# Two-layer transformer trunk with top-k attention, causal convolution and gated branches

A Trainium2 kernel in Tile, and a series of changes to it. Each change is traced through the code, then its result is given.

Each of the two layers projects 256 tokens of width 2048 through weights streamed from HBM; `load_unit` fetches a `raw` tile, `high` and `low` split it on Scalar and Vector into two float32r parts, and TensorE adds three part products into PSUM. Attention, indexing, convolution and normalization are generators in `stages` and `pending`, advanced by `background` as the unit count grows, while convolution tap steps wait in `waiting` until `drain` or `flush` issues them. Most large SBUF work tiles share 13 `s8` buffers and a single long `yT` buffer. The gate and output products at the end of a layer go through `run`, which loads seven woven entries ahead and splits three ahead, with Vector and Sync kept in written order by `manual_schedule`. Elsewhere, apart from a `manual_schedule` near the start of a layer and explicit edges such as `issue_after`, Tile orders work by the tiles' reads and writes and by priorities.

## The inputs

The reference program's inputs, by name, type and shape:

~~~text
x: float32 [1, 256, 2048]
norm_w: float32 [2, 2048]
w_in: float32 [2, 2048, 18064]
conv_w: float32 [2, 31, 1, 1024]
conv_b: float32 [2, 1024]
conv_ln_w: float32 [2, 1024]
conv_ln_b: float32 [2, 1024]
w_a_out: float32 [2, 1024, 2048]
w_b_out: float32 [2, 1024, 2048]
w_c_out: float32 [2, 1024, 2048]
w_out: float32 [2, 2048, 2048]
final_norm_w: float32 [2048]
~~~

## The kernel

This version passes the check below. Parts that the changes do not touch are left out, as marked.

~~~python
from contextlib import ExitStack, contextmanager, nullcontext
from functools import partial
import concourse.bass as bass
import concourse.tile as tile
from concourse import mybir
from concourse._compat import with_exitstack
F32 = mybir.dt.float32
F32R = mybir.dt.float32r
AF = mybir.ActivationFunctionType
ALU = mybir.AluOpType
AX = mybir.AxisListType
P = 128
S = 256
NT = S // P
D = 2048
KD = D // P
CW = 1024
KC = CW // P
DEPTH = 2
NH = 8
NIH = 16
TOPK = 64
TAPS = 31
PRE = 2
TAP_GAP = 2
LATER = 10
URGENT = 10 ** 6
PAD = TAPS - 1
EPS = 1e-6
NEG = -1e30
TAKEN = -3e38
SCALE = float(128 ** -0.5)
WI_SCALE = float(16 ** -0.5 * 128 ** -0.5)
O_QA, O_KA, O_VA, O_ZA = 0, 1024, 1280, 1536
O_QI, O_KI, O_WI = 2560, 4608, 4736
O_UA, O_UG, O_ZB = 4752, 5776, 6800
O_QC, O_KC, O_VC, O_ZC, O_G = 7824, 8848, 9872, 10896, 11920
P_CW, P_CB, P_LW, P_LB, P_END = 0, 248, 256, 264, 272
C_NW, C_ID, C_ONE, C_CB, C_SM, C_UP, C_COS, C_SIN, C_PR = (
    0, 32, 160, 288, 544, 672, 800, 1056, 1312)
C_END = C_PR + DEPTH * P_END
@with_exitstack
def trunk(ctx: ExitStack, tc: tile.TileContext, x, w_in, xt, w_a, w_b, w_c, w_out,
          fnw, consts, out):
    nc = tc.nc
    uid = [0]
    def nm(s):
        uid[0] += 1
        return f"{s}_{uid[0]}"
    cp = ctx.enter_context(tc.tile_pool(name="consts", bufs=1))
    wp = ctx.enter_context(tc.tile_pool(name="weights", bufs=1))
    sp = ctx.enter_context(tc.tile_pool(name="slots", bufs=1))
    tp = ctx.enter_context(tc.tile_pool(name="temps", bufs=1))
    dp = ctx.enter_context(tc.tile_pool(name="scratch", bufs=1, space=bass.MemoryType.DRAM))
    ap = ctx.enter_context(tc.tile_pool(name="acc", bufs=2, space=bass.MemoryType.PSUM))
    last_banks = ctx.enter_context(ExitStack())
    mp = [None]
    def bank_pool(name, bufs):
        last_banks.close()
        mp[0] = last_banks.enter_context(tc.tile_pool(name=nm(name), bufs=bufs, space=bass.MemoryType.PSUM))
    bank_pool("mm", 2)
    cst = cp.tile([P, C_END], F32, name="cst")
    xin = x.rearrange("(t p) d -> p t d", p=P)
    first = [None]
    def queued():
        return tc.issue_after(first[0].ins) if first[0] is not None else nullcontext()
    LONG = -(-KC * (S + PAD) // P) * P
    x0n = sp.tile([P, LONG], F32, tag="yT", bufs=1, name="x0n")[:, :C_ID + S]
    idle = tp.tile([P, P], F32, tag="sc", bufs=2, name="idle")
    nc.vector.memset(idle, 0.0)
    eps = cp.tile([P, 1 + 24], F32, name="eps")[:, :1]
# ... lines 72 to 75 left out
    upper_r, ones_r = (cp.tile([P, P], F32R, name=n) for n in ("upper_r", "ones_r"))
    def heads(a, n):
        return a.unsqueeze(1).to_broadcast([a.shape[0], n, a.shape[-1]])
    smask2 = heads(cst[:, C_SM:C_SM + P], 2)
    cos1, sin1 = cst[:, C_COS:C_COS + S], cst[:, C_SIN:C_SIN + S]
    cos2, sin2 = heads(cos1, 2), heads(sin1, 2)
    def slot(dt=F32):
        return sp.tile([P, KC, S], dt, tag="s8", bufs=13, name=nm("s8"))
    def long_tile(name):
        return sp.tile([P, LONG], F32, tag="yT", bufs=1, name=nm(name))[:, :KC * (S + PAD)].rearrange("p (k t) -> p k t", k=KC)
    def long_slot():
        return long_tile("long")[:, :, :S]
    def big():
        return [slot(), slot()]
    def at(b, k):
        return b[k // KC][:, k % KC, :]
    def parts(n):
        return [slot(F32R).rearrange("p (k w) t -> p k w t", w=2) for _ in range(n // 4)]
    class Lazy(list):
        def __init__(self, n, make):
            super().__init__([None] * n)
            self.make = make
        def __getitem__(self, i):
            if super().__getitem__(i) is None:
                self[i] = self.make()
            return super().__getitem__(i)
    def part(b, i, k, n=1, ts=slice(0, S)):
        return b[k // 4][:, k % 4:k % 4 + n, i, ts]
    def hi(b, k, n=1, ts=slice(0, S)):
        return part(b, 0, k, n, ts)
    def lo(b, k, n=1, ts=slice(0, S)):
        return part(b, 1, k, n, ts)
    def split_at(b, k, n, src, ts=slice(0, S)):
        split(hi(b, k, n, ts), lo(b, k, n, ts), src)
    def mm_tile():
        return mp[0].tile([P, 1024], F32, tag="mm", name=nm("mm"))
    def acc_tile():
        return ap.tile([P, 2, 512], F32, tag="acc", name=nm("acc"))
    def t4():
        return tp.tile([P, 1024], F32, tag="t4", bufs=4, name=nm("t4"))
    def ev():
        return tp.tile([P, 512], F32, tag="ev", bufs=3, name=nm("ev"))
    def small(w=16, bufs=8):
        return tp.tile([P, w], F32, tag=f"sm{w}", bufs=bufs, name=nm("sm"))
    waiting = []
    count = [0]
    stages = []
    def advance(e):
        try:
            e[1] = count[0] + next(e[0])
        except StopIteration:
            stages.remove(e)
    pending = []
    @contextmanager
    def behind():
        with tc.high_priority(), tc.issue_after(newest_parts[0].ins), tc.issue_after(newest_parts[1].ins):
            yield
    def step_on(e):
        with behind():
            try:
                e[0] = count[0] + next(e[1])
            except StopIteration:
                pending.remove(e)
    tails = []
    def run_tails(now):
        while tails and tails[0][0] <= now:
            with behind():
                tails.pop(0)[1]()
    def settle():
        while pending:
            step_on(pending[0])
        run_tails(count[0] + 99)
    def background(mm):
        run_tails(count[0])
        while pending and pending[0][0] <= count[0]:
            step_on(pending[0])
        for e in stages[:2]:
            if e[1] <= count[0]:
                with tc.issue_after(mm.ins):
                    advance(e)
                break
    def start(gen):
        stages.append([gen, 0])
    def finish():
        while stages:
            advance(stages[0])
    due, gap = [0], [TAP_GAP]
    hold = [False]
    def drain(after):
        if waiting and not hold[0] and count[0] >= due[0]:
            due[0] = max(due[0] + gap[0], count[0])
            with tc.issue_after(after.ins):
                waiting.pop(0)()
    def flush():
        with tc.issue_after(newest_parts[1].ins):
            while waiting:
                waiting.pop(0)()
    newest = [None]
    newest_parts = [None, None]
    def load_unit(w, k0, kn, segs, dst=None):
        n = sum(c for _, c in segs)
        raw = wp.tile([P, kn, n], F32, tag="raw", bufs=5, name=nm("raw"))
        if dst is None:
            dst = (wp.tile([P, kn, n], F32R, tag=t, bufs=3, name=nm(t)) for t in ("wh", "wl"))
        count[0] += 1
        with tc.high_priority():
            o = 0
            for c0, c in segs:
                src = w[k0 * P:(k0 + kn) * P, c0:c0 + c].rearrange("(k p) c -> p k c", p=P)
                if count[0] == 1:
                    for k in range(kn):
                        nc.scalar.dma_start(raw[:, k, o:o + c], src[:, k, :])
                else:
                    with queued():
                        dma = nc.sync.dma_start(raw[:, :, o:o + c], src)
                    if count[0] <= 8:
                        first[0] = dma
                o += c
# ... lines 194 to 197 left out
    def high(u):
        with tc.high_priority():
            newest_parts[0] = nc.scalar.copy(u[1], u[0])
    def low(u):
        with tc.high_priority():
            newest_parts[1] = sub = nc.vector.tensor_sub(u[2], u[0], u[1].bitcast(F32))
        drain(sub)
# ... lines 205 to 209 left out
    def mult(o, lhsT, rhs, start, stop):
        newest[0] = nc.tensor.matmul(o, lhsT, rhs, start=start, stop=stop, skip_group_check=True)
        return newest[0]
# ... lines 213 to 229 left out
    def away(srcs, tmp, offset=None):
# ... lines 231 to 233 left out
        z = dp.tile([n, 4, 32, 4, k * 32], F32, tag=f"z{k}", bufs=4, name=nm("z"))
# ... lines 235 to 242 left out
    def back(z, y):
        nc.gpsimd.dma_start(y.rearrange("p (t a) k i -> p t (a k i)", a=4), z.rearrange("t b c a e -> (b c) t (a e)"))
    def turned(srcs, use, later=LATER, tmp=None, offset=None, least=None):
        n = len(srcs)
        if tmp is None:
            tmp = tp.tile([P, n * 512], F32, tag="zt", bufs=1, name=nm("zt"))
        c = srcs[0].shape[1]
        z = away([v.rearrange("p (k e) -> p k e", e=P) for v in srcs], tmp[:, :n * c], offset)
        def rest():
            y = tp.tile([P, n * 512], F32, tag="zy", bufs=1, name=nm("zy"))
# ... lines 253 to 258 left out
    def by_feature(y):
        return y.rearrange("p u k i -> p k u i")
    def blocks(v):
        return v.rearrange("p k (u i) -> p k u i", i=32)
    def chunk_F(w, c0, act, nk, use, later=LATER):
        turned(chunk_N(w, [(c0, 512)], act, nk), use, later)
# ... lines 265 to 269 left out
    def summed(acc):
# ... lines 271 to 274 left out
        return v, v3
    def chunk_first(act, units, accs=None, ks=(0, KD)):
        acc = accs or token_accs()
        for k0 in range(*ks, 2):
# ... lines 279 to 292 left out
    def opens(acc):
# ... lines 294 to 296 left out
        return True
    def token_products(accs, n, w_, act, k0, ku, nk, ts, banks=False):
        for i, j in ((0, 0), (1, 0), (0, 1)):
            for t, acc in zip(ts, accs):
# ... lines 301 to 305 left out
    def token_accs():
        acc = acc_tile()
        return [acc[:, t, :] for t in range(NT)]
    def chunk_N(w, segs, act, nk, ku=2, accs=None, ks=None, banks=False):
        n = sum(c for _, c in segs)
        if accs is None:
# ... lines 312 to 316 left out
    def weight_parts():
# ... lines 318 to 320 left out
        return [wp.tile([P, 2, 512], F32R, tag=t, bufs=3, name=nm(t)) for t in ("wh", "wl")]
    class Unit:
        size, before, early, more, now, after = 1, (), (), (), (), ()
        def __init__(self, load, products):
            self.load, self.products = load, products
    def plain(w, c0, act, k0, accs, nk, banks=False, ts=range(NT)):
        def products(u):
            return token_products(accs(), 512, u[1:], act, k0, 2, nk, ts, banks)
        def load():
            u = load_unit(w, k0, 2, [(c0, 512)], weight_parts())
            count[0] -= 1
            return u
        return Unit(load, products)
    def halves(tiles):
        return [v[:, i * 512:(i + 1) * 512] for v in tiles for i in range(2)]
    def quarters(v):
        v = v.rearrange("p (k a) t -> p k (a t)", a=2)
        return [v[:, i, :] for i in range(4)]
# ... lines 339 to 345 left out
    def seven(w, cols, act, sums, banks, keep, by_transfer, long=()):
        X, W, Z, Y = range(4)
        held = {}
        V, U2, U1, R5 = range(4)
        def combine(op, dst, a, b):
            dst, a, b = ({"b": banks, "k": keep}[n][0][i] for n, i in (dst, a, b))
            op(dst, a, b)
        def block(b, h):
            k, n = (int(i) - 1 for i in b)
            k = k * 4 + h * 2
            return w[k * P:(k + 2) * P, cols[n]:cols[n] + 512].rearrange("(k p) c -> p k c", p=P)
        def fetch(b):
            if b in long:
                v = sp.tile([P, LONG], F32, tag="yT", bufs=1, name=nm("long"))[:, :2048].rearrange("p (k c) -> p k c", k=4)
            else:
                v = slot().rearrange("p (k a) t -> p k (a t)", a=2)
            with tc.high_priority():
                for h in range(2):
                    held[b, h] = v[:, h * 2:h * 2 + 2, :]
                    nc.sync.dma_start(held[b, h], block(b, h))
        def add(h, to, b):
            nc.vector.tensor_add(held[to, h], held[to, h], held[b, h])
        def sub(h, b, a, k0, t, bank):
            ts = slice(t * P, (t + 1) * P)
            def load():
                if (b, h) not in held:
                    k, n = (int(i) - 1 for i in b)
                    u = load_unit(w, k * 4 + h * 2, 2, [(cols[n], 512)], weight_parts())
                    count[0] -= 1
                    held[b, h] = u[0]
                    return u
                return (held[b, h], *weight_parts())
            def products(u):
                for i, j in ((0, 0), (1, 0), (0, 1)):
                    for k in range(2):
                        mm = mult(banks[0][bank], part(a, i, k0 + h * 2 + k, 1, ts)[:, 0, :], u[1 + j][:, k, :],
                                  opens(banks[0][bank]), False)
                return mm
            u = Unit(load, products)
            u.size = 0.5
            return u
        def grow(h, to, b):
            nc.gpsimd.dma_start(held[to, h], block(b, h), accum_op=ALU.add)
# ... lines 389 to 408 left out
        return fetch, subs, lambda q, t: keep[0][extra[q, t]] if (q, t) in extra else None
    def run(units, tasks):
        tasks = list(tasks)
        got = {}
        def ahead(n):
            if n + 7 < len(units):
                for f in units[n + 7].before:
                    f()
                got[n + 7] = units[n + 7].load()
            with tc.high_priority():
                if 0 <= n + 4 < len(units):
                    for f in units[n + 4].early:
                        f()
            if 0 <= n + 3 < len(units):
                high(got[n + 3])
                low(got[n + 3])
                with tc.high_priority():
                    for f in units[n + 3].more:
                        f()
        for n in range(-7, 0):
            ahead(n)
        for n, u in enumerate(units):
            ahead(n)
            count[0] += u.size
            run_tails(count[0])
            mm = u.products(got.pop(n))
            with tc.high_priority():
                for f in u.now:
                    f()
                for f in u.after:
                    tasks.insert(0, f)
                if u.size == 1 and tasks:
                    tasks.pop(0)()
            background(mm)
        with tc.high_priority():
            for f in tasks:
                f()
# ... lines 446 to 458 left out
    def warm_sqrt():
        d = small(1)
        tc.keep_in_program_order(nc.scalar.activation(d, eps, AF.Sqrt))
# ... lines 462 to 469 left out
    def split(h, l, src):
        nc.scalar.copy(h, src)
        nc.vector.tensor_sub(l, src, h.bitcast(F32))
    def pair(n):
        return tuple(wp.tile([P, 1024], F32R, tag=t, bufs=1, name=nm(t))[:, :n] for t in ("ph", "pl"))
# ... lines 475 to 505 left out
    def sigmoid_of(y):
        sg = t4().rearrange("p (u k i) -> p u k i", k=4, i=32)
        nc.scalar.activation(sg, y, AF.Sigmoid)
        return sg
    def gate(c0, o, b, w, hx, done=None, more=2):
        def use(k, y):
            sg = sigmoid_of(y)
            yield 1
            while done is not None and done.count(k // 4) < NT:
                advance(stages[0])
            nc.vector.tensor_mul(y, y, sg)
            nc.vector.tensor_mul(y, y, blocks(o[:, k:k + 4, :]).rearrange("p k u i -> p u k i"))
            split(blocks(hi(b, k, 4)), blocks(lo(b, k, 4)), by_feature(y))
        for k in range(0, KC, 4):
            chunk_F(w, c0 + k * P, hx, KD, partial(use, k), LATER + more if k else LATER - 1)
    def tap_products(dst, yT, pr, j, q):
        for i in range(4):
            c = j * 4 + i
            wq, y = pr[:, P_CW + c * TAPS + q:P_CW + c * TAPS + q + 1], yT[:, c, q:q + S]
            if q:
                nc.scalar.activation(dst[:, i, :], y, AF.Copy, scale=wq)
            else:
                nc.scalar.activation(dst[:, i, :], y, AF.Identity, scale=wq, bias=pr[:, P_CB + c:P_CB + c + 1])
# ... lines 529 to 540 left out
    def late_split(b, k, src):
        h = hi(b, k, 4)
        nc.scalar.copy(h, src)
        tails.append([count[0] + 1, partial(nc.vector.tensor_sub, lo(b, k, 4), src, h.bitcast(F32))])
# ... lines 545 to 549 left out
    x1 = dp.tile([NT, P, D], F32, name="x1")
    def next_x():
        return Lazy(KD // KC, slot), Lazy(KD // 4, lambda: parts(4)[0])
    xn = next_x()
    def load_x(k, n=2):
        with tc.high_priority(offset=URGENT), queued():
            first[0] = nc.sync.dma_start(xn[0][k // KC][:, k % KC:k % KC + n, :], xt[:, C_ID + k * S:C_ID + (k + n) * S].rearrange("p (k t) -> p k t", t=S))
# ... lines 557 to 560 left out
    for layer in range(DEPTH):
# ... lines 562 to 568 left out
        rb = tp.tile([P, S], F32, tag="rb", bufs=1, name=nm("rb"))
        seg = [[(O_UG, 512)], [(O_UA, 512)]]
        with tc.manual_schedule(engines={nc.vector.engine}), ExitStack() as order:
# ... lines 572 to 581 left out
            def low_x(i):
                k = i * 2
                xs = xT[k // KC][:, k % KC:k % KC + 2, :]
                nc.vector.tensor_sub(lo(hx, k, 2), xs, hi(hx, k, 2).bitcast(F32))
# ... lines 586 to 611 left out
            def load(n=1):
                for _ in range(n):
                    if todo:
                        loaded.append(load_unit(w, *todo.pop(0)))
# ... lines 616 to 622 left out
            def advance_units(k0):
                load()
                convert()
                return next_unit(k0), None
            def next_unit(k0):
                _, wh, wl = ready.pop(0)
                return [(k0 + k, (wh[:, k, :], wl[:, k, :])) for k in range(wh.shape[1])]
            state = {}
            def x_at(k):
                return xT[k // KC][:, k % KC, :] if layer or k else x0n[:, C_ID:]
            def x_high(k):
                for j in range(k, k + 2):
                    nc.scalar.activation(hi(ux, j)[:, 0, :], x_at(j), AF.Copy, scale=nw[:, j:j + 1])
# ... lines 636 to 662 left out
            def step(k):
                x_high(k)
                high(loaded[0])
                x_low(k)
                low(loaded[0])
                ready.append(loaded.pop(0))
                for q in {4: (0,), 6: (2, 4), 8: (6,), 10: (8,), 12: (10, 12), 14: (14,)}.get(k, ()):
                    x_square(q)
# ... lines 671 to 735 left out
            else:
                order.close()
                ga, ua = both = token_accs(), token_accs()
                for c, *r_ in runs:
# ... lines 740 to 748 left out
        if layer == 0:
            last_x()
        yT = long_tile("yT")
        nc.vector.memset(yT[:, :, 0:PAD], 0.0)
        cv = slot()
        products = Lazy(1, slot)
        def taps(j, yT=yT, cv=cv, pr=pr, products=products):
            cs = cv[:, j * 4:j * 4 + 4, :]
            def home(q):
                return products[0][:, q % 2 * 4:q % 2 * 4 + 4, :] if q else cs
            def step(q):
                if q > 1:
                    with tc.high_priority():
                        nc.vector.tensor_add(cs, cs, home(q - 1))
                if q < TAPS:
                    tap_products(home(q), yT, pr, j, q)
            waiting.extend(partial(step, q) for q in range(TAPS + 1))
        def use_u(j, y, yT=yT):
            nc.scalar.copy(blocks(yT[:, j * 4:j * 4 + 4, PAD:]), by_feature(y))
            taps(j)
            yield 0
        with tc.high_priority():
            for t in range(NT):
                nc.vector.scalar_tensor_tensor(sgs[t], ua[t], state["r"][:, t:t + 1], sgs[t], op0=ALU.mult, op1=ALU.mult)
        turned(sgs, partial(use_u, 0))
        g = chunk_N(w, [(O_UG + 4 * P, 512)], hx, KD)
        sgs = [ev() for _ in range(NT)]
        with tc.high_priority():
            for t in range(NT):
                nc.scalar.activation(sgs[t], g[t], AF.Sigmoid)
        a = chunk_N(w, [(O_UA + 4 * P, 512)], hx, KD)
        with tc.high_priority():
            for t in range(NT):
                nc.vector.tensor_mul(sgs[t], a[t], sgs[t])
        turned(sgs, partial(use_u, 1))
        qi = [slot(F32R).rearrange("p a b -> p (a b)").rearrange("p (h t) -> p h t", t=P) for _ in range(2)]
        qi0 = slot().rearrange("p a b -> p (a b)")
        ks = slot(F32R)
        ki = [ks[:, i:i + 1, :] for i in range(2)]
        hold[0] = True
        indexed = []
        def use_i(h, e, y, qi=qi, qi0=qi0, indexed=indexed):
            nt = S - TOPK
            nc.vector.tensor_add(y[:, 4:6], y[:, 4:6], y[:, 6:8])
            for c0, u in ((TOPK, slice(0, 4)), (0, slice(4, 6))):
                ec = blocks(e[:, :, c0:c0 + (u.stop - u.start) * 32])
                nc.vector.tensor_add(ec, ec, by_feature(y[:, u]))
            s = t4()[:, :4 * nt].rearrange("p (k t) -> p k t", k=4)
            nc.scalar.copy(s[0:64], e[64:128])
            nc.scalar.copy(s[64:128], e[0:64])
            yield 1
            for v, c in ((e, cos1), (s, sin1)):
                nc.vector.tensor_mul(v, v, heads(c[:, TOPK:], 4))
            nc.vector.tensor_add(qi0[:, h * TOPK:(h + 4) * TOPK].rearrange("p (k t) -> p k t", k=4), e[:, :, :TOPK],
                                 s[:, :, :TOPK])
            nc.vector.tensor_add(e[:, :, TOPK:], e[:, :, TOPK:], s[:, :, TOPK:])
            split(*(v[:, h:h + 4, :] for v in qi), e[:, :, TOPK:])
            indexed.append(h)
        hq = slot(F32R).rearrange("p a (b t) -> p (a b) t", t=P)
        for v in range(KD // 4):
            nc.scalar.copy(hq[:, v * 4:v * 4 + 4, :].rearrange("p k (w t) -> p k w t", w=2), hx[v][:, :, :, TOPK:P])
        kiT = tp.tile([P, S], F32, tag="rb", bufs=1, name=nm("kiT")).unsqueeze(1)
        va = [sp.tile([P, NT, 2 * P], F32R, tag=v, bufs=1, name=nm(v)) for v in ("vah", "val")]
        wi = small(NIH, 2)
        wi2 = tp.tile([P, NIH // 2], F32, tag="wi2", bufs=1, name=nm("wi2"))
        def use_ki(y, ki=ki, kiT=kiT):
            yield from rope_F(kiT, y)
            split(*ki, kiT)
# ... lines 817 to 852 left out
        kaT = sp.tile([P, 2, S], F32, tag="kaT", bufs=1, name=nm("kaT"))
# ... lines 854 to 864 left out
        def index_first(qi0=qi0, kiT=kiT, wi2=wi2, bias=bias, indexed=indexed):
            while len(indexed) < NIH // 4:
                yield 1
            cb = cst[:, C_CB + P:C_CB + S]
            sc = tp.tile([P, S], F32, tag="sc", bufs=2, name=nm("sc"))[:, :P]
            bs = tp.tile([P, S], F32, tag="bias", bufs=2, name=nm("bias"))
            ps = mm_tile()
            for i in range(NIH // 2):
                nc.tensor.matmul(ps[:, i * P:(i + 1) * P], qi0[:, i * P:(i + 1) * P], kiT[:, 0, :P],
                                 start=True, stop=True)
            rl = t4()
            nc.scalar.activation(rl, ps, AF.Relu)
            for i in range(NIH // 2):
                r_ = rl[:, i * P:(i + 1) * P]
                if i == 0:
                    nc.vector.tensor_scalar(sc, r_, wi2[:, :1], None, op0=ALU.mult)
                else:
                    nc.vector.scalar_tensor_tensor(sc, r_, wi2[:, i:i + 1], sc, op0=ALU.mult, op1=ALU.add)
            yield 4
            up = slice(TOPK, P)
            nc.scalar.copy(bs[up, :P], sc[:TOPK, :])
            nc.vector.tensor_add(sc[up, :], sc[up, :], bs[up, :P])
            nc.vector.tensor_add(sc[up, :], sc[up, :], cb[up, :])
            choose(sc[up, :], bs[up, :P], cb[up, :], up)
            nc.vector.tensor_copy(bs[:TOPK, :P], cb[:TOPK, :])
            bias[0] = bs
        def index(qi=qi, ki=ki, wi=wi, bias=bias, indexed=indexed):
            while len(indexed) < NIH // 4:
                yield 1
            cb = cst[:, C_CB:C_CB + S]
            sc = tp.tile([P, S], F32, tag="sc", bufs=2, name=nm("sc"))
            bs = tp.tile([P, S], F32, tag="bias", bufs=2, name=nm("bias"))
            for g in range(NIH // 4):
                ps = mm_tile()
                for q in range(4):
                    hd = g * 4 + q
                    for n, (i, j) in enumerate(((0, 0), (0, 1), (1, 0))):
                        nc.tensor.matmul(ps[:, q * S:(q + 1) * S], qi[i][:, hd, :], ki[j][:, 0, :],
                                         start=n == 0, stop=n == 2)
                rl = t4()
                nc.scalar.activation(rl, ps, AF.Relu)
                for q in range(4):
                    hd = g * 4 + q
                    nc.vector.scalar_tensor_tensor(sc, rl[:, q * S:(q + 1) * S], wi[:, hd:hd + 1],
                                                   cb if hd == 0 else sc, op0=ALU.mult, op1=ALU.add)
                yield 2
            choose(sc, bs, cb, slice(0, P))
            bias[1] = bs
        start(index_first())
        start(index())
        hold[0] = False
        gap[0] = 3
        qaT = slot()
        roped = {}
        def use_a(h, y, qaT=qaT, roped=roped):
            yield from rope_F(qaT[:, h:h + 4, :], y)
            roped[h] = count[0]
        for h in range(0, NH, 4):
            chunk_F(w, O_QA + h * P, hx, KD, partial(use_a, h), LATER if h else LATER - 1)
        qcT = slot()
        def use_q(h, y, qcT=qcT):
            nc.scalar.mul(blocks(qcT[:, h:h + 4, :]), by_feature(y), SCALE)
            yield 0
        chunk_F(w, O_QC, hx, KD, partial(use_q, 0))
        finish()
        attended = []
        def attend(t, cs, qaT=qaT, roped=roped, kaT=kaT, qk=qk, va=va, bias=bias, attended=attended):
            n = (t + 1) * P
            nh = 4 * len(cs)
            blks = [(ci, s) for ci in range(len(cs)) for s in range(t + 1)]
            while True:
                wait = roped.get(cs[-1] * 4, count[0]) + (3 if t else 12) - count[0]
                if wait <= 0:
                    break
# ... lines 939 to 947 left out
            for q in range(nh):
# ... lines 949 to 953 left out
                else:
                    nc.tensor.matmul(ps[:, q * n:(q + 1) * n], qaT[:, c * 4 + q % 4, ts_], kaT[:, c, :n],
                                     start=True, stop=True)
            lg = t4()
            l3 = lg.rearrange("p (h s) -> p h s", h=nh)
            nc.vector.scalar_tensor_tensor(l3, ps.rearrange("p (h s) -> p h s", h=nh), SCALE,
                                           heads(bias[t][:, :n], nh), op0=ALU.mult, op1=ALU.add)
            mx, sm = small(nh), small(nh)
            nc.vector.tensor_reduce(mx, l3, op=ALU.max, axis=AX.X, negate=True)
            for q in range(nh):
                nc.scalar.activation(l3[:, q, :], l3[:, q, :], AF.Exp, bias=mx[:, q:q + 1],
# ... lines 965 to 972 left out
            yield 7
            ph, pl = pair(1024)
            with behind():
                for b in range(2):
                    split(*(v[:, b * 512:(b + 1) * 512].rearrange("p (q a i) -> p q a i", q=4, a=4) for v in (ph, pl)),
                          by_feature(y[:, b * 4:b * 4 + 4]))
            yield 5
            po = mm_tile()
            for b, (ci, s) in enumerate(blks):
                cols = slice(cs[ci] * P, (cs[ci] + 1) * P)
                for i, (u, v) in enumerate(((va[0], ph), (va[0], pl), (va[1], ph))):
                    nc.tensor.matmul(po[:, ci * 512:(ci + 1) * 512], u[:, s, cols], v[:, b * 512:(b + 1) * 512],
                                     start=s == 0 and i == 0, stop=s == t and i == 2)
            for ci, c in enumerate(cs):
                nc.scalar.copy(qaT[:, c * 4:c * 4 + 4, ts_],
                               po[:, ci * 512:(ci + 1) * 512].rearrange("p (h t) -> p h t", h=4))
                attended.append(c)
        for job in ((1, (0,)), (0, (0, 1)), (1, (1,))):
            start(attend(*job))
        chunk_F(w, O_QC + 4 * P, hx, KD, partial(use_q, 4))
        kcT = slot()
        def use_k(h, y, kcT=kcT):
            nc.scalar.copy(blocks(kcT[:, h:h + 4, :]), by_feature(y))
            yield 0
        for h in range(0, NH, 4):
            chunk_F(w, O_KC + h * P, hx, KD, partial(use_k, h))
        gap[0] = 2
        ga = parts(KC)
        gate(O_ZA, qaT, ga, w, hx, attended)
        vc = slot()
        vcr = vc.rearrange("p a b -> p (a b)").rearrange("p (t f) -> p t f", t=NT)
        for j in range(2):
            a = chunk_N(w, [(O_VC + j * 512, 512)], hx, KD)
            for t in range(NT):
                with tc.high_priority():
                    nc.scalar.copy(vcr[:, t, j * 512:(j + 1) * 512], a[t])
        finish()
        settle()
        def diag(b):
            return (b[:, :512].rearrange("p (h t) -> p h t", h=2)[:, :, 0:P],
                    b[:, 512:768].rearrange("p (h t) -> p h t", h=2))
        stuck = []
        def stick(h0, stuck=stuck, qcT=qcT, kcT=kcT, vcr=vcr, diag=diag):
            kp = [sp.tile([P, NT, 2 * P], F32R, tag=v, bufs=1, name=nm(v)).rearrange("p a (b t) -> p (a b) t", t=P)
# ... lines 1017 to 1021 left out
            yield 2
            pss = [mm_tile() for _ in range(2)]
            for h in range(4):
                for n, (i, j) in enumerate(((0, 0), (0, 1), (1, 0))):
# ... lines 1026 to 1066 left out
            vp = [sp.tile([P, NT, 2 * P], F32R, tag=v, bufs=1, name=nm(v)).rearrange("p a b -> p (a b)")
# ... lines 1068 to 1075 left out
            for q in range(4):
                for n, (i, j) in enumerate(((0, 0), (0, 1), (1, 0))):
                    nc.tensor.matmul(po[:, q * S:(q + 1) * S], vp[i][:, q * P:(q + 1) * P],
                                     wp_[j][:, q * S:(q + 1) * S], start=q % 2 == 0 and n == 0, stop=False,
                                     skip_group_check=True)
            for q in range(4):
                lb, o = pairs[q // 2][1], q % 2
                nc.tensor.matmul(po[:, q * S + P:(q + 1) * S], vcr[:, 1, (h0 + q) * P:(h0 + q + 1) * P],
                                 lb[:, 512 + o * P:512 + (o + 1) * P], start=False, stop=True, skip_group_check=True)
            nc.scalar.copy(qcT[:, h0:h0 + 4, :], po.rearrange("p (h t) -> p h t", h=4))
            stuck.extend([h0 // 4] * NT)
            yield 1
        def sticks(stick=stick):
            for h0 in range(0, NH, 4):
                yield from stick(h0)
        start(sticks())
# ... lines 1092 to 1094 left out
            nc.vector.scalar_tensor_tensor(l, v, 1.0 / CW, h.bitcast(F32), op0=ALU.mult, op1=ALU.subtract)
            return h, l
        def summed_parts(ps, vs):
            for i, v in enumerate(vs):
                nc.tensor.matmul(ps, ones_r, v, start=i == 0, stop=i == 1)
        normed = []
        def conv_norm(cv=cv, pr=pr, normed=normed, stuck=stuck):
            while len(stuck) < NH // 4 * NT:
                yield 1
            def folded(dst, a, b):
                n = a.shape[-1]
                nc.vector.tensor_add(dst[:, :n], a, b)
                while n > S:
                    n //= 2
                    nc.vector.tensor_add(dst[:, :n], dst[:, :n], dst[:, n:2 * n])
                return dst[:, :S]
            flat = cv.rearrange("p c t -> p (c t)")
            vs = mean_parts(folded(t4(), flat[:, :1024], flat[:, 1024:]))
            yield 3
            ps = mm_tile()
            summed_parts(ps[:, :S], vs)
            sqs = []
            for i in range(2):
                cs = cv[:, i * 4:i * 4 + 4, :]
                nc.vector.tensor_sub(cs, cs, heads(ps[:, :S], 4))
                sqs.append(t4())
                nc.scalar.activation(sqs[i].rearrange("p (c t) -> p c t", c=4), cs, AF.Square)
            vs = mean_parts(folded(sqs[0], *sqs))
            yield 6
            ps = mm_tile()
            summed_parts(ps[:, :S], vs)
            r = rsqrt_mean(ps[:, :S], 1, t4())
            for i in range(2):
                cs = cv[:, i * 4:i * 4 + 4, :]
                nc.vector.tensor_mul(cs, cs, heads(r, 4))
                sg = t4()
                for c in range(4):
                    cc = i * 4 + c
                    lw, lb = pr[:, P_LW + cc:P_LW + cc + 1], pr[:, P_LB + cc:P_LB + cc + 1]
                    nc.scalar.activation(sg[:, c * S:(c + 1) * S], cs[:, c, :], AF.Sigmoid, bias=lb, scale=lw)
                    nc.scalar.activation(cs[:, c, :], cs[:, c, :], AF.Identity, bias=lb, scale=lw)
                nc.vector.tensor_mul(cs, cs, sg.rearrange("p (c t) -> p c t", c=4))
                normed.extend([i] * NT)
# ... lines 1138 to 1152 left out
        def merge(b, j, t, y, sg):
            dst = mg[j // 2][:, j % 2, t, :]
            if b == 0:
                nc.vector.tensor_mul(dst, y[t], sg[t])
            else:
                nc.vector.tensor_mul(sg[t], y[t], sg[t])
                nc.vector.tensor_add(dst, dst, sg[t])
        for j in range(4):
            if j == 3:
                gc = parts(KC)
                gate(O_ZC, qcT, gc, w, hx, stuck)
                flush()
                start(conv_norm())
                gb = Lazy(KC // 4, lambda: parts(4)[0])
                gate(O_ZB, cv, gb, w, hx, normed, more=-1)
            g = chunk_N(w, [(O_G + j * 512, 512)], hx, KD)
            sg = [ev() for _ in range(NT)]
            with tc.high_priority():
                for t in range(NT):
                    nc.scalar.activation(sg[t], g[t], AF.Sigmoid)
            if j == 0:
                settle()
            y = chunk_N(w_a[layer], [(j * 512, 512)], ga, KC)
            with tc.high_priority():
                for t in range(NT):
                    merge(0, j, t, y, sg)
        finish()
        hs, v = parts(KC), long_slot()
        for i in (0, 4):
            nc.vector.tensor_add(v[:, i:i + 4, :], hi(hx, i, 4).bitcast(F32), lo(hx, i, 4).bitcast(F32))
        list(forms(v))
        for i in (4, 0):
            split_at(hs, i, 4, v[:, i:i + 4, :])
        def banks():
            return Lazy(1, lambda: [mp[0].tile([P, 512], F32, tag="bk", name=nm("bk")) for _ in range(4)])
        units, woven, fetches = [], [], []
        for b, j in ((2, 0), (2, 2), (1, 0), (1, 2)):
            og, act, wb = O_G + b * D, (gb, gc)[b - 1], (w_b, w_c)[b - 1][layer]
            g_banks, kept = banks(), Lazy(1, lambda: halves([t4(), t4()]))
            fetch, subs, share = seven(w, (og + (j + 1) * 512, og + j * 512), hx, hs, g_banks, kept, ("12", "21"),
                                       ("22",) if b == 2 else ())
            base = len(units)
            woven += [(base + (2.5 + 0.75 * n if b == 1 else 4.7 + 0.68 * n), u) for n, u in enumerate(subs)]
            ys, gs = [], []
            for q in (1, 0):
                def g(q=q, g_banks=g_banks):
                    return g_banks[0][q * 2:q * 2 + 2]
                def sg(q=q, kept=kept):
                    return kept[0][q * 2:q * 2 + 2]
                def gates(b, c, q, g, sg, share):
                    for t in range(NT):
                        v, to = g()[t], sg()[t]
                        if share(q, t) is not None:
                            nc.vector.tensor_add(to, v, share(q, t))
                            v = to
                        nc.scalar.activation(to, v, AF.Sigmoid)
                    if b == 1 and c == 3:
                        warm_sqrt()
                def close(b, c, t, y, sg):
                    merge(b, c, t, y[0], sg())
                    if b == 1 and t == NT - 1:
                        turned([mg[c // 2][:, c % 2, t, :] for t in range(NT)], partial(use_m, c), LATER - (3, 1, -1, 3)[c],
                               t4() if c % 2 else None)
                c, y = j + 1 - q, Lazy(1, token_accs)
                gs += [plain(w, og + c * 512, hx, k, g, KD, True) for k in range(KC, KD, 2)]
                ys.append([plain(wb, c * 512, act, k, partial(y.__getitem__, 0), KC) for k in range(0, KC, 2)])
                gs[-1].now = [partial(gates, b, c, q, g, sg, share)]
                gs[-1].after = [partial(close, b, c, t, y, sg) for t in reversed(range(NT))]
            if j == 0:
                ys = [[*ys[0][:2], *ys[1][:2]], [*ys[0][2:], *ys[1][2:]]]
                if b == 1:
                    ys[0][-1].now = [settle]
            m = 4 + b
            units += ys[0] + ys[1] + gs[4:m] + gs[:4] + gs[m:]
            fetches.append((fetch, (base - 2, base + 1) if b == 1 else (base + 4, base + 6)))
        last = layer == DEPTH - 1
        ssq = small(8).rearrange("p (t j) -> p t j", t=NT)
        if last:
            xfr = Lazy(NT, lambda: slot().rearrange("p a b -> p (a b)"))
            fw = Lazy(1, lambda: slot().rearrange("p a b -> p (a b)"))
        else:
            xn = next_x()
# ... lines 1235 to 1266 left out
        def ask(q):
            xcs[q] = residual(q * 512, 512)
# ... lines 1269 to 1284 left out
        def stretch(q, *ks):
            return [plain(wo, q * 512, mx, k, partial(accs, q), KD, q in (p0, p0 + 1)) for k in ks]
# ... lines 1287 to 1291 left out
        if last:
            units += (stretch(2, 0, 2, 4, 6) + stretch(3, 0, 2, 4, 6) + stretch(2, 8, 10) + stretch(1, 8, 10)
                      + closing(2, 12, 14) + closing(0, 8, 10, 12, 14) + closing(1, 12, 14))
            units[base + 10].before = [*units[base + 10].before, lambda: nc.sync.dma_start(fw[0], fnw.partition_broadcast(P))]
            woven += [(base + 1.2 + 0.9 * n, u) for n, u in enumerate(subs)]
        else:
            units += (stretch(0, 0, 2, 4, 6) + stretch(1, 0, 2, 4, 6) + stretch(0, 8, 10) + stretch(1, 8, 10)
                      + closing(0, 12, 14) + closing(1, 12, 14) + closing(2, 8, 10, 12, 14) + closing(3, 8, 10, 12, 14))
            woven += [(base + 1.5 + 1.2 * n, u) for n, u in enumerate(subs)]
        for fetch, at in (*fetches, (fetch, (base - 1, base + 1))):
            for n, b in zip(at, ("11", "22")):
                units[n].before = [*units[n].before, partial(fetch, b)]
        woven = sorted([*enumerate(units), *woven], key=lambda e: e[0])
        bank_pool("banks", 4)
        with tc.manual_schedule(engines={nc.vector.engine, nc.sync.engine}):
            run([u for _, u in woven], [])
        bank_pool("mm", 2)
        if not last:
            continue
        known, half = small(2), small(2)
        with tc.high_priority(offset=URGENT):
            nc.vector.reduce_sum(known, ssq[:, :, :3], axis=AX.X)
            nc.vector.tensor_scalar(half, known, -0.5 / D, -0.5 * EPS, op0=ALU.mult, op1=ALU.add)
# ... lines 1315 to 1318 left out
        with tc.high_priority():
            nc.vector.tensor_add(xc[:, 0, :], acc[3][0], xc[:, 0, :])
        oh, ol = ([slot(F32R).rearrange("p (k a) t -> p k (a t)", a=2) for _ in range(2)] for _ in range(2))
        for k0 in range(0, KC, 2):
            ks = slice(k0 % 4, k0 % 4 + 2)
            unit(w_out[layer], KC + k0, 2, [(c0, n)], dst=(oh[k0 // 4][:, ks, :], ol[k0 // 4][:, ks, :]))
        for t in range(NT):
            m, r, b = (small(1) for _ in range(3))
            kn, hf, ss = known[:, t:t + 1], half[:, t:t + 1], ssq[:, t, 3:4]
            if t < NT - 1:
                for h in range(2):
                    token_products([accs[t]], n, (oh[h], ol[h]), mx, KC + h * 4, 4, KD, [t], True)
                emit_x(xc, [accs[t]], 3, c0, [t])
            else:
# ... lines 1333 to 1383 left out
def kernel(x, norm_w, w_in, conv_w, conv_b, conv_ln_w, conv_ln_b, w_a_out, w_b_out, w_c_out, w_out,
# ... lines 1385 to 1388 left out
    def col(a, k):
        return np.asarray(a).reshape(DEPTH, k, P).transpose(2, 0, 1)
# ... lines 1391 to 1401 left out
    for name, a in ins.items():
        a = np.ascontiguousarray(a)
        arrays[f"in_{name}_dram"] = a
        args.append(nc.dram_tensor(f"in_{name}_dram", a.shape, mybir.dt.from_np(a.dtype), kind="ExternalInput").ap())
    args.append(nc.dram_tensor("out_0_dram", (S, D), F32, kind="ExternalOutput").ap())
# ... lines 1407 to 1411 left out
~~~

## The check

Each version is built for the chip and then run in the instruction-level simulator with its race detector on. The run must end, and the outputs must be finite and agree with the reference within bounds. A version can fail by a data race (a PSUM bank conflict among them), a semaphore race, a deadlock, NaN or inf, wrong values, a read of memory that it has not written, or a refusal by the build. The simulator fills memory that was never written with NaN and refuses most reads of bytes that still belong to an earlier tile. Tile gives a tile its slot at its first write; tiles of one tag take their slots in the order in which the code first writes them, while other ready work may be reordered; a deadlock over slots is found when the kernel is built.

## Change 1, to the kernel above

~~~diff
--- before.py
+++ after.py
@@ -355,10 +355,7 @@
             k = k * 4 + h * 2
             return w[k * P:(k + 2) * P, cols[n]:cols[n] + 512].rearrange("(k p) c -> p k c", p=P)
         def fetch(b):
-            if b in long:
-                v = sp.tile([P, LONG], F32, tag="yT", bufs=1, name=nm("long"))[:, :2048].rearrange("p (k c) -> p k c", k=4)
-            else:
-                v = slot().rearrange("p (k a) t -> p k (a t)", a=2)
+            v = slot().rearrange("p (k a) t -> p k (a t)", a=2)
             with tc.high_priority():
                 for h in range(2):
                     held[b, h] = v[:, h * 2:h * 2 + 2, :]
@@ -757,11 +754,10 @@
             def home(q):
                 return products[0][:, q % 2 * 4:q % 2 * 4 + 4, :] if q else cs
             def step(q):
-                if q > 1:
-                    with tc.high_priority():
-                        nc.vector.tensor_add(cs, cs, home(q - 1))
                 if q < TAPS:
                     tap_products(home(q), yT, pr, j, q)
+                if q > 1:
+                    nc.vector.tensor_add(cs, cs, home(q - 1))
             waiting.extend(partial(step, q) for q in range(TAPS + 1))
         def use_u(j, y, yT=yT):
             nc.scalar.copy(blocks(yT[:, j * 4:j * 4 + 4, PAD:]), by_feature(y))
@@ -785,7 +781,6 @@
         qi0 = slot().rearrange("p a b -> p (a b)")
         ks = slot(F32R)
         ki = [ks[:, i:i + 1, :] for i in range(2)]
-        hold[0] = True
         indexed = []
         def use_i(h, e, y, qi=qi, qi0=qi0, indexed=indexed):
             nt = S - TOPK
~~~

The change has `fetch` take every block from `slot()`, puts `tap_products` before the `tensor_add` in `step` at ordinary priority, and no longer sets `hold[0]` to True. Two things are to be checked: whether the 13 `s8` buffers can hold block "22" beside every tile still alive then, and whether each half of `products[0]` is added into `cs` before `tap_products` rewrites it.

In the `b == 2` passes `hx` keeps four `s8` buffers (`KD // 4`), and `hs`, `gb`, `gc` and `mg` two each: `gc` is being read, `gb` is kept for `b == 1`, and `mg` collects the merges. That makes 12. Block "11", fetched before unit `base + 4`, is the thirteenth. Block "22", fetched before unit `base + 6`, now asks `slot()` for a fourteenth.

Its DMA stands on `nc.sync`, which `manual_schedule` keeps in written order together with `nc.vector`. The `raw` load of unit 6 is written behind it and waits. The `low` of unit 6 waits for that load, and every later `low` waits behind it on Vector. Only subs 0 and 1, at 4.7 and 5.38, stand before unit 6; the later subs that still need "11" never get their `wl`. So "11" keeps its buffer, "22" never receives one, and Sync never moves.

In the taps, step q writes half `q % 2`, whose earlier content `home(q - 2)` was added in step q - 1, so that order is right. The build stops at the `fetch` DMA.

Verdict: it deadlocks.

Result: the version deadlocked.

~~~text
DeadlockException: Deadlock detected!
Tile s8_1023_5948 (needed by I-5949, InstDMACopy from kernel.py::362) is waiting for a slot of tag 's8' of pool 'slots' (bufs=13); all of that tag's slots are held by s8_1010_5907, s8_1022_5945, s8_3_87, s8_4_88, s8_5_89, s8_658_4040, s8_659_4041, s8_6_90, s8_813_4894, s8_814_4895, s8_966_5731, s8_993_5871, s8_994_5872.
If the tiles on a line above must be live at the same time, raise bufs= for their tag or give some of them another tag.
  line 1402, in kernel: with tile.TileContext(nc) as tc:
~~~

## Change 2, to the kernel above

This one passes the check and is taken as given; some later changes start from it.

~~~diff
--- before.py
+++ after.py
@@ -43,22 +43,13 @@
 def trunk(ctx: ExitStack, tc: tile.TileContext, x, w_in, xt, w_a, w_b, w_c, w_out,
           fnw, consts, out):
     nc = tc.nc
-    uid = [0]
-    def nm(s):
-        uid[0] += 1
-        return f"{s}_{uid[0]}"
     cp = ctx.enter_context(tc.tile_pool(name="consts", bufs=1))
     wp = ctx.enter_context(tc.tile_pool(name="weights", bufs=1))
     sp = ctx.enter_context(tc.tile_pool(name="slots", bufs=1))
     tp = ctx.enter_context(tc.tile_pool(name="temps", bufs=1))
     dp = ctx.enter_context(tc.tile_pool(name="scratch", bufs=1, space=bass.MemoryType.DRAM))
     ap = ctx.enter_context(tc.tile_pool(name="acc", bufs=2, space=bass.MemoryType.PSUM))
-    last_banks = ctx.enter_context(ExitStack())
-    mp = [None]
-    def bank_pool(name, bufs):
-        last_banks.close()
-        mp[0] = last_banks.enter_context(tc.tile_pool(name=nm(name), bufs=bufs, space=bass.MemoryType.PSUM))
-    bank_pool("mm", 2)
+    mp = ctx.enter_context(tc.tile_pool(name="mm", bufs=2, space=bass.MemoryType.PSUM))
     cst = cp.tile([P, C_END], F32, name="cst")
     xin = x.rearrange("(t p) d -> p t d", p=P)
     first = [None]
@@ -79,6 +70,10 @@
     smask2 = heads(cst[:, C_SM:C_SM + P], 2)
     cos1, sin1 = cst[:, C_COS:C_COS + S], cst[:, C_SIN:C_SIN + S]
     cos2, sin2 = heads(cos1, 2), heads(sin1, 2)
+    uid = [0]
+    def nm(s):
+        uid[0] += 1
+        return f"{s}_{uid[0]}"
     def slot(dt=F32):
         return sp.tile([P, KC, S], dt, tag="s8", bufs=13, name=nm("s8"))
     def long_tile(name):
@@ -108,7 +103,7 @@
     def split_at(b, k, n, src, ts=slice(0, S)):
         split(hi(b, k, n, ts), lo(b, k, n, ts), src)
     def mm_tile():
-        return mp[0].tile([P, 1024], F32, tag="mm", name=nm("mm"))
+        return mp.tile([P, 1024], F32, tag="mm", name=nm("mm"))
     def acc_tile():
         return ap.tile([P, 2, 512], F32, tag="acc", name=nm("acc"))
     def t4():
@@ -159,11 +154,11 @@
     def finish():
         while stages:
             advance(stages[0])
-    due, gap = [0], [TAP_GAP]
+    due = [0]
     hold = [False]
     def drain(after):
         if waiting and not hold[0] and count[0] >= due[0]:
-            due[0] = max(due[0] + gap[0], count[0])
+            due[0] = count[0] + TAP_GAP
             with tc.issue_after(after.ins):
                 waiting.pop(0)()
     def flush():
@@ -913,7 +908,6 @@
         start(index_first())
         start(index())
         hold[0] = False
-        gap[0] = 3
         qaT = slot()
         roped = {}
         def use_a(h, y, qaT=qaT, roped=roped):
@@ -976,7 +970,7 @@
                 for b in range(2):
                     split(*(v[:, b * 512:(b + 1) * 512].rearrange("p (q a i) -> p q a i", q=4, a=4) for v in (ph, pl)),
                           by_feature(y[:, b * 4:b * 4 + 4]))
-            yield 5
+            yield 3
             po = mm_tile()
             for b, (ci, s) in enumerate(blks):
                 cols = slice(cs[ci] * P, (cs[ci] + 1) * P)
@@ -996,7 +990,6 @@
             yield 0
         for h in range(0, NH, 4):
             chunk_F(w, O_KC + h * P, hx, KD, partial(use_k, h))
-        gap[0] = 2
         ga = parts(KC)
         gate(O_ZA, qaT, ga, w, hx, attended)
         vc = slot()
@@ -1098,9 +1091,7 @@
             for i, v in enumerate(vs):
                 nc.tensor.matmul(ps, ones_r, v, start=i == 0, stop=i == 1)
         normed = []
-        def conv_norm(cv=cv, pr=pr, normed=normed, stuck=stuck):
-            while len(stuck) < NH // 4 * NT:
-                yield 1
+        def conv_norm(cv=cv, pr=pr, normed=normed):
             def folded(dst, a, b):
                 n = a.shape[-1]
                 nc.vector.tensor_add(dst[:, :n], a, b)
@@ -1176,7 +1167,6 @@
             with tc.high_priority():
                 for t in range(NT):
                     merge(0, j, t, y, sg)
-        finish()
         hs, v = parts(KC), long_slot()
         for i in (0, 4):
             nc.vector.tensor_add(v[:, i:i + 4, :], hi(hx, i, 4).bitcast(F32), lo(hx, i, 4).bitcast(F32))
@@ -1184,7 +1174,7 @@
         for i in (4, 0):
             split_at(hs, i, 4, v[:, i:i + 4, :])
         def banks():
-            return Lazy(1, lambda: [mp[0].tile([P, 512], F32, tag="bk", name=nm("bk")) for _ in range(4)])
+            return Lazy(1, lambda: halves([mm_tile(), mm_tile()]))
         units, woven, fetches = [], [], []
         for b, j in ((2, 0), (2, 2), (1, 0), (1, 2)):
             og, act, wb = O_G + b * D, (gb, gc)[b - 1], (w_b, w_c)[b - 1][layer]
@@ -1192,7 +1182,7 @@
             fetch, subs, share = seven(w, (og + (j + 1) * 512, og + j * 512), hx, hs, g_banks, kept, ("12", "21"),
                                        ("22",) if b == 2 else ())
             base = len(units)
-            woven += [(base + (2.5 + 0.75 * n if b == 1 else 4.7 + 0.68 * n), u) for n, u in enumerate(subs)]
+            woven += [(base + 2.5 + 0.75 * n, u) for n, u in enumerate(subs)]
             ys, gs = [], []
             for q in (1, 0):
                 def g(q=q, g_banks=g_banks):
@@ -1222,9 +1212,8 @@
                 ys = [[*ys[0][:2], *ys[1][:2]], [*ys[0][2:], *ys[1][2:]]]
                 if b == 1:
                     ys[0][-1].now = [settle]
-            m = 4 + b
-            units += ys[0] + ys[1] + gs[4:m] + gs[:4] + gs[m:]
-            fetches.append((fetch, (base - 2, base + 1) if b == 1 else (base + 4, base + 6)))
+            units += ys[0] + ys[1] + gs[4:5] + gs[:4] + gs[5:]
+            fetches.append((fetch, (base - 2, base + 1) if base else (2, 4)))
         last = layer == DEPTH - 1
         ssq = small(8).rearrange("p (t j) -> p t j", t=NT)
         if last:
@@ -1302,10 +1291,8 @@
             for n, b in zip(at, ("11", "22")):
                 units[n].before = [*units[n].before, partial(fetch, b)]
         woven = sorted([*enumerate(units), *woven], key=lambda e: e[0])
-        bank_pool("banks", 4)
         with tc.manual_schedule(engines={nc.vector.engine, nc.sync.engine}):
             run([u for _, u in woven], [])
-        bank_pool("mm", 2)
         if not last:
             continue
         known, half = small(2), small(2)
~~~

## Change 3, on top of change 2

~~~diff
--- before.py
+++ after.py
@@ -350,10 +350,7 @@
             k = k * 4 + h * 2
             return w[k * P:(k + 2) * P, cols[n]:cols[n] + 512].rearrange("(k p) c -> p k c", p=P)
         def fetch(b):
-            if b in long:
-                v = sp.tile([P, LONG], F32, tag="yT", bufs=1, name=nm("long"))[:, :2048].rearrange("p (k c) -> p k c", k=4)
-            else:
-                v = slot().rearrange("p (k a) t -> p k (a t)", a=2)
+            v = slot().rearrange("p (k a) t -> p k (a t)", a=2)
             with tc.high_priority():
                 for h in range(2):
                     held[b, h] = v[:, h * 2:h * 2 + 2, :]
~~~

The change removes the `long` branch of `fetch`, so that every fetched block, "22" of the `b == 2` passes included, takes its tile from `slot()`. Two things are to be checked: whether the 13 `s8` buffers cover both fetched blocks while `gb`, `gc`, `hx`, `hs` and `mg` are alive, and whether work queued behind that fetch on `nc.sync` is not needed to free its slot.

With the branch gone, the argument `long` has no effect, and "22" of both `b == 2` passes takes an `s8` buffer in place of the `yT` one. Four buffers belong to `hx`, two each to `hs`, `gc` and `mg`, and one to `gb[0]`: 11. The first pass fetches "11" before unit 2 and "22" before unit 4, both in `ahead` calls with negative n, which makes 13. `gb[1]`, made by the `Lazy` list when the pending `use` for `k == 4` splits its result, is one tile too many.

That `split` is stepped by `background`, after the fetches. Its Scalar copy has no buffer, so its Vector `tensor_sub` cannot start, and `manual_schedule` lets no later Vector instruction pass. The next blocked `low` is that of woven entry 4; one sub, entry 3, has been split by then. The later subs over "11" and "22" never get their low parts, hence neither tile is released.

The fetch itself is served, but the `nc.sync` loads fill the five `raw` buffers, which wait for `low`. `gb[1]` waits for a fetched block, and the blocks wait for Vector behind `gb[1]`.

Verdict: it deadlocks.

Result: the version deadlocked.

~~~text
DeadlockException: Deadlock detected!
Tile s8_1021_5945 (needed by I-5946, InstTensorCopy from kernel.py::463) is waiting for a slot of tag 's8' of pool 'slots' (bufs=13); all of that tag's slots are held by s8_1002_5895, s8_1013_5914, s8_2_87, s8_3_88, s8_4_89, s8_5_90, s8_657_3965, s8_658_3966, s8_812_4883, s8_813_4884, s8_965_5731, s8_992_5871, s8_993_5872.
Tile raw_1035_6001 (needed by I-6002, InstDMACopy from kernel.py::185) is waiting for a slot of tag 'raw' of pool 'weights' (bufs=5); all of that tag's slots are held by raw_1010_5906, raw_1016_5919, raw_1019_5925, raw_1024_5950, raw_1027_5968.
If the tiles on a line above must be live at the same time, raise bufs= for their tag or give some of them another tag.
  line 1391, in kernel: with tile.TileContext(nc) as tc:
~~~

## Change 4, on top of change 2

~~~diff
--- before.py
+++ after.py
@@ -780,7 +780,6 @@
         qi0 = slot().rearrange("p a b -> p (a b)")
         ks = slot(F32R)
         ki = [ks[:, i:i + 1, :] for i in range(2)]
-        hold[0] = True
         indexed = []
         def use_i(h, e, y, qi=qi, qi0=qi0, indexed=indexed):
             nt = S - TOPK
@@ -907,7 +906,6 @@
             bias[1] = bs
         start(index_first())
         start(index())
-        hold[0] = False
         qaT = slot()
         roped = {}
         def use_a(h, y, qaT=qaT, roped=roped):
~~~

The change removes both assignments to `hold[0]`, so `drain` may issue waiting tap steps while the index inputs are being produced. Two things are to be checked: whether `products[0]`, `qi`, `qi0`, `ks` and `hq` all get `s8` slots in their order of first write without a circular wait, and whether every tap step still reaches `cs` before `conv_norm` reads `cv`.

`products` is `Lazy(1, slot)`, so its buffer is taken when `tap_products` runs at q = 1. By the printed lines, alive together are four buffers of `hx`, one of `cv`, `products[0]`, two of `qi`, and one each of `qi0`, `ks` and `hq`: 11 of 13. `qaT` and `qcT` make 13, and `finish()` completes both index stages before `kcT`. A tap step reads `yT`, `pr`, `cs` and its own products and writes `cs` and those products. The index stages read `qi`, `qi0`, `ki` and `kiT`. Neither side reads a result of the other, so whichever tile comes first in the tag's order, its release needs no result of the other side.

`hold` starts as `[False]`, so `drain` pops `waiting` from the front whenever `count[0] >= due[0]`. Step q first adds `home(q - 1)` and then writes half `q % 2`, whose old content was added in step q - 1. `settle()` ahead of the `j` loop completes both `use_u` calls, so by then all 64 steps have entered the list. `flush()` empties it before `start(conv_norm())`, so every tap is in `cv` when the normalization reads it.

Verdict: it passes the check.

Result: the version passed the check.

## Change 5, to the kernel above

~~~diff
--- before.py
+++ after.py
@@ -912,8 +912,6 @@
             bias[1] = bs
         start(index_first())
         start(index())
-        hold[0] = False
-        gap[0] = 3
         qaT = slot()
         roped = {}
         def use_a(h, y, qaT=qaT, roped=roped):
@@ -976,7 +974,7 @@
                 for b in range(2):
                     split(*(v[:, b * 512:(b + 1) * 512].rearrange("p (q a i) -> p q a i", q=4, a=4) for v in (ph, pl)),
                           by_feature(y[:, b * 4:b * 4 + 4]))
-            yield 5
+            yield 3
             po = mm_tile()
             for b, (ci, s) in enumerate(blks):
                 cols = slice(cs[ci] * P, (cs[ci] + 1) * P)
~~~

The change deletes the lines that set `hold[0]` to False and `gap[0]` to 3, and shortens the yield before `po` in `attend` from 5 to 3. Two things are to be checked: whether the steps left for `flush()`, in both layers, can get an `s8` slot for `products[0]` and finish before `conv_norm`, and whether the earlier `po` gets an `mm` buffer without a circular wait.

`hold[0] = True` in layer 0 is now never lowered, so `drain` pops nothing afterwards, and in layer 1 all 64 steps are left for `flush()`. Alive there are four `s8` buffers of `hx`, two each of `ga` and `mg`, and one of `qcT`: 9. `cv` and `products[0]` make 11. `gc` is not yet written: its first `use` is queued nine counts on, of which eight pass before `flush()`, and by then `sticks` has read `kcT` and `vc`. The steps read `yT` and `pr`, and `yT` is next asked for by `long_slot()`, later. `flush()` writes every step before `start(conv_norm())`, so `conv_norm` reads a complete `cv`.

In `attend`, the logits `ps` is read by `scalar_tensor_tensor` ahead of `yield 7`, so no `ps` stays held to the `po` segment. `ph` and `pl` are written by `split` before `yield 3`; the `po` matmuls read them, and `nc.scalar.copy` reads `po` in the same segment. An `mm` buffer is thus freed by reads already written, and the shorter pause adds no wait on a later tile.

Verdict: it passes the check.

Result: the version passed the check.
